# A change to a kernel

A Trainium2 kernel in raw Bass. Each change is traced through the code before it is run; then its result is given, and at the end why.

## The inputs

From the reference program:

~~~python
D_MODEL = 1024
BATCH = 1
SEQ = 1024
DEPTH = 2
DEC_BATCH = 1
DEC_SEQ = 32
PAST_LEN = 512
CHUNK = 64
N_EVEN = (DEPTH + 1) // 2
N_ODD = DEPTH // 2
SSM_WIDTH = D_MODEL // 2
SSM_GROUP = 16
SSM_GROUPS = SSM_WIDTH // SSM_GROUP
SSM_STATE = 64
DT_MIN = 1e-3
DT_MAX = 1e-1
HEAD_DIM = 64
N_HEADS = (D_MODEL // 2) // HEAD_DIM
N_KV_HEADS = 2
GQ = N_HEADS // N_KV_HEADS
WINDOW = 128
WINDOW_CHUNKS = WINDOW // CHUNK
ROPE_THETA = 10000.0
EVEN_IN = SSM_WIDTH + (N_HEADS + 2 * N_KV_HEADS) * HEAD_DIM
CONV_WIDTH = 3
N_MEM = 256
X_HEADS = 4
X_HEAD_DIM = D_MODEL // X_HEADS
D_FF = 2816
EPS = 1e-6
NEG = -1e30
kernel_name = 'hybrid_s5_swa_shortconv_stream_step'
F32 = jnp.float32
~~~

The reference program's inputs, by name, type and shape:

~~~text
x_prompt: float32 [1, 1024, 1024]
x_sample: float32 [1, 32, 1024]
mem_prompt: float32 [1, 256, 1024]
cache_win_k: float32 [1, 1, 128, 2, 64]
cache_win_v: float32 [1, 1, 128, 2, 64]
state_ssm_re: float32 [1, 1, 32, 64]
state_ssm_im: float32 [1, 1, 32, 64]
state_conv_mix: float32 [1, 1, 2, 1024]
state_conv_ffn: float32 [2, 1, 2, 2816]
cache_mem_k: float32 [2, 1, 256, 4, 256]
cache_mem_v: float32 [2, 1, 256, 4, 256]
norm_mix: float32 [2, 1024]
norm_xattn: float32 [2, 1024]
norm_ffn: float32 [2, 1024]
norm_final: float32 [1024]
w_in_even: float32 [1, 1024, 1280]
w_out_even: float32 [1, 1024, 1024]
ssm_a_re: float32 [1, 32, 64]
ssm_a_im: float32 [1, 32, 64]
ssm_log_dt: float32 [1, 32, 64]
ssm_b_re: float32 [1, 32, 64, 16]
ssm_b_im: float32 [1, 32, 64, 16]
ssm_c_re: float32 [1, 32, 16, 64]
ssm_c_im: float32 [1, 32, 16, 64]
ssm_d: float32 [1, 32, 16]
w_glu: float32 [1, 512, 512]
attn_sinks: float32 [1, 8]
w_in_odd: float32 [1, 1024, 3072]
conv_mix_w: float32 [1, 3, 1024]
w_out_odd: float32 [1, 1024, 1024]
xattn_wq: float32 [2, 1024, 1024]
xattn_wkv: float32 [2, 1024, 2048]
xattn_wo: float32 [2, 1024, 1024]
ffn_w_up: float32 [2, 1024, 5632]
ffn_conv_w: float32 [2, 3, 2816]
ffn_w_down: float32 [2, 2816, 1024]
~~~

## The kernel

This version passes the check below. Parts that the changes do not touch are left out, as marked.

~~~python
from contextlib import ExitStack
import numpy as np
import concourse.bass as bass
from concourse import mybir
F32, F32R, I32 = mybir.dt.float32, mybir.dt.float32r, mybir.dt.int32
ALU = mybir.AluOpType
ACT = mybir.ActivationFunctionType
AX = mybir.AxisListType
P = 128
D, KT = 1024, 8
SEQ, DEC = 1024, 32
NCH, CW = 3, 354
TW = NCH * CW
S0 = TW - DEC
F_FF, FT = 2816, 22
NMEM = 256
HEADS = 4
CK, NCK = 8, SEQ // 8
# ... lines 19 to 25 stand in the diff
for _name, _b, _tl in PHASES:
    N0[_name], T0[_name] = _n, _t
    _n, _t = _n + _b, _t + _tl
NBLOCKS, NTILES = _n, _t
NEXT = {a[0]: b[0] for a, b in zip(PHASES, PHASES[1:])}
COLS = {}
# ... lines 32 to 37 left out
NCOL = _c
INP = ["k", "v", "Rk", "u0", "VT", "u1", "u2", "u3", "q0", "q1", "Rq0", "q2", "Rq1", "q3", "Rq2", "Rq3"]
INP_BLOCKS = [x for x in INP if x[0] != "R" and x != "VT"]
class Steps:
    def __init__(self, sem, names):
        self.sem, self.n = sem, len(names)
        self.k = {x: i + 1 for i, x in enumerate(names)}
    def at(self, name, i=0):
        return self.sem, i * self.n + self.k[name]
# ... lines 47 to 55 left out
def build(nc, a):
    with ExitStack() as ctx:
        cursor = [16512]
        def place(name, shape, dt=F32, offset=None):
            size = (4 * int(np.prod(shape[1:])) + 31) // 32 * 32
            if offset is None:
                offset = cursor[0]
                cursor[0] += size
            return nc.alloc_sbuf_tensor_at(name, shape, dt, offset=(offset + 31) // 32 * 32)
        def region(start, limit):
            start = (start + 31) // 32 * 32
            pos = [start]
            def put(name, shape, dt=F32):
                t = place(name, shape, dt, offset=pos[0])
                pos[0] += (4 * int(np.prod(shape[1:])) + 31) // 32 * 32
                assert pos[0] <= limit, (name, pos[0] - limit)
                return t
            return put
        def sem(name):
            return ctx.enter_context(nc.semaphore(name))
        X = place("X", [P, KT, TW])
        xh_off = cursor[0]
        XH = place("XH", [P, KT, TW], F32R)
# ... lines 79 to 90 stand in the diff
        IDENT = place("IDENT", [P, P])
        ONES = place("ONES", [P, P])
        EPSC = place("EPSC", [P, 1])
        RHO8 = place("RHO8", [P, 16])
        SMALL = place("SMALL", [P, 64])
        arena, end = cursor[0], 229344
        put = region(arena, end)
        MR = put("MR", [P, KT, NMEM])
        MH = put("MH", [P, KT, NMEM], F32R)
        ML = put("ML", [P, KT, NMEM], F32R)
# ... lines 101 to 103 left out
        put = region(xh_off, x_end)
        PR, PI = put("PR", [P, 16, 8, 16]), put("PI", [P, 16, 8, 16])
# ... lines 106 to 110 left out
        CR, CI, NCI = put("CR", [P, 16, 16]), put("CI", [P, 16, 16]), put("NCI", [P, 16, 16])
# ... lines 112 to 114 left out
        put = region(hh_off, hh_end)
        ERP, EIP = put("ERP", [P, 16, NCK + 1]), put("EIP", [P, 16, NCK + 1])
        put = region(arena, end)
        UJ = put("UJ", [P, 4, CK, CC])
# ... lines 119 to 147 stand in the diff
        put = region(arena, end)
        SQ = put("SQ", [P, 2, TW])
        XQ = put("XQ", [P, 2, TW])
        KX = put("KX", [P, 2, 2, NMEM])
        VX = put("VX", [P, 2, 2, 2, P])
        PX, PXT, OX = put("PX", [P, 2, NMEM]), put("PXT", [P, 2, 2, P]), put("OX", [P, 2, NMEM])
        NX = put("NX", [P, 3, 4])
        put = region(arena + (2 * 4 * TW + 31) // 32 * 32, end)
# ... lines 156 to 161 left out
        PS = ctx.enter_context(nc.psum_tensor("PS", [P, 8, 512], F32))
        def pset(s):
            return PS[:, 3 * s:3 * s + 3, 0:CW]
        def col(name, j=0, w=1):
            c = COLS[name][0] + j
            return COL[:, c:c + w]
        def tiled(x):
            return x.rearrange("p (c w) -> p c w", c=NCH)
# ... lines 170 to 174 left out
        tile_done = sem("tile_done")
# ... lines 176 to 187 left out
        add = {q: sem(f"add_{q}") for q in ADDS}
        names = []
        for x in INP:
# ... lines 191 to 194 left out
            elif x[0] == "u":
                names += [x, x + "P", x + "S"]
            elif x != "VT":
                names += [x]
        ivec = Steps(sem("inp_vec"), names)
# ... lines 200 to 209 stand in the diff
                        + [s + str(j) for j in four for s in ("sig", "hi")])
        glu_vec = Steps(sem("glu_vec"), ["z"] + [f"bl{j}" for j in four] + [f"gl{j}" for j in four]
                        + [s + str(j) for j in four for s in ("mul", "lo")])
        xv, xa, xp, xld, xz = {}, {}, {}, {}, {}
        for l in (0, 1):
            xv[l] = Steps(sem(f"x{l}_vec"), ["q0", "q1"] + [f"{s}{t}" for k in range(12) for s, t in (
# ... lines 216 to 222 left out
        for l in (0, 1):
            fv[l] = Steps(sem(f"f{l}_vec"), ["gate0", "w0", "st0", "a0", "b0", "c0", "sm0", "hid0", "gate1", "lo0", "w1", "st1",
                                             "a1", "b1", "c1", "sm1", "hid1", "lo1"])
            fa[l] = Steps(sem(f"f{l}_act"), [s + str(e) for e in (0, 1) for s in ("silu", "na", "nb", "hi")])
            fz[l] = sem(f"f{l}_zeroed")
        cv = Steps(sem("c1_vec"), [s + str(e) for e in (0, 1) for s in ("cc", "zc", "w", "st", "a", "b", "c", "cr", "hid", "lo")])
        ca = Steps(sem("c1_act"), [s + str(e) for e in (0, 1) for s in ("na", "nb", "hi")])
        cz = sem("c1_zeroed")
# ... lines 231 to 237 stand in the diff
            def chain(s):
                count = [0]
                def do(ins):
                    count[0] += 1
                    ins.then_inc(s, 1)
                    dv.wait_ge(s, count[0])
                    return count[0]
                do.count = count
                return do
# ... lines 247 to 253 left out
            R = [AS[:, k, :] for k in range(24)]
# ... lines 255 to 261 left out
            def exp(out, x, k, r, p):
# ... lines 263 to 351 left out
            mark["P"] = do(dv.tensor_tensor(PI[:], PI[:], T1[:], ALU.add))
# ... lines 353 to 368 left out
            def last_adds(ph, first_tile, nxt):
                for m in range(KT + 1):
                    if m < KT:
                        dv.wait_ge(tile_done, first_tile + m)
                        dv.wait_ge(add[ph], ADDS[ph] - 2 * KT + m + 1)
                        dv.tensor_tensor(tiled(X[:, m, :]), tiled(X[:, m, :]), pset(m % 2), ALU.add).then_inc(add[ph], 1)
                    if m >= 1 and nxt != "fin":
                        norm_lo(nxt, m - 1)
            dv.wait_ge(kv_copy, 32)
            dv.wait_ge(tile_done, N0["inp"])
# ... lines 379 to 389 left out
            for j, x in enumerate(INP):
                ps = pset(j % 2)
                if x != "VT":
                    dv.wait_ge(tile_done, T0["inp"] + j + 1)
# ... lines 394 to 411 left out
                elif x[0] == "R":
# ... lines 413 to 415 left out
                    dv.tensor_tensor(tiled(dst), ps, tiled(SIN[:]), ALU.mult).then_inc(ivec.sem, 1)
                    dv.wait_ge(*ivec.at(y))
                    dv.tensor_tensor(qr, qr, COS[:], ALU.mult).then_inc(ivec.sem, 1)
                    dv.wait_ge(*ivec.at("cos_" + y))
                    if y == "k":
                        dv.tensor_tensor(KB[:, P:P + SEQ], LNV[:, 0:SEQ], qr[:, 0:SEQ], ALU.add).then_inc(ivec.sem, 1)
# ... lines 422 to 515 stand in the diff
                dv.memset(HH[:, :, SEQ:S0].bitcast(F32), 0.0).then_inc(xz[l], 1)
                dv.memset(HL[:, :, SEQ:S0].bitcast(F32), 0.0).then_inc(xz[l], 1)
                dv.wait_ge(xz[l], 2)
                def head(i, first):
# ... lines 520 to 681 left out
        def _(pe):
# ... lines 683 to 695 left out
            def block_b(n, s, marks, H=HH, L=HL, k0=0):
                pe.wait_ge(w_lo, n + 1)
                for o in range(4):
                    pe.wait_ge(*marks[o])
                    def lhs(k):
                        return (WH[:, s, k * 512 + o * P:k * 512 + (o + 1) * P], WL[:, s, k * 512 + o * P:k * 512 + (o + 1) * P])
                    for k in range(2):
                        wh, wl = lhs(k)
                        for c in range(NCH):
                            mm = mms(PS[:, 3 * (o % 2) + c, 0:CW], wh, wl, chunk(H[:, k0 + k, :], c), chunk(L[:, k0 + k, :], c),
                                     k == 0, k == 1)
                    mm.then_inc(tile_done, 1)
# ... lines 708 to 746 left out
            for q in range(2):
                for t in range(16):
# ... lines 749 to 751 left out
                    mm = pe.matmul(o, PI[r, t].rearrange("p i c -> p (i c)"), NCI[r, t, :], start=False, stop=True, skip_group_check=True)
# ... lines 753 to 756 left out
            for j, x in enumerate(INP):
# ... lines 758 to 760 left out
                if x == "VT":
                    pe.wait_ge(*ivec.at("v"))
                    for t in range(9):
                        w = P if t < 8 else DEC
                        c0 = t * P if t < 8 else S0
                        mm = pe.transpose(PS[0:w, 3 * s + t // 4, (t % 4) * P:(t % 4 + 1) * P], VTT[:, c0:c0 + w], IDENT[:])
                    mm.then_inc(tile_done, 1)
                elif x[0] == "R":
# ... lines 769 to 771 left out
                    for c in range(NCH):
                        mm = pe.matmul(PS[:, 3 * s + c, 0:CW], ROT[:], chunk(QR[:, QSLOT[x[1:]], :], c), start=True, stop=True)
                    mm.then_inc(tile_done, 1)
                else:
                    if j == 0:
                        pe.wait_ge(n_lo["inp"], KT)
                    tile_a(n, n % 2, s)
                    n += 1
# ... lines 780 to 832 stand in the diff
                if g >= 8:
                    pe.wait_ge(ssm_act, g - 7)
                r = slice(64 * q, 64 * q + 64)
# ... lines 836 to 863 stand in the diff
                def head(i, first):
                    for s in (0, 1):
                        pe.wait_ge(w_lo, i * 4 + (n + s + 1))
                        if first:
# ... lines 868 to 879 left out
                    for k in range(12):
                        t = k
                        if t < 9:
# ... lines 883 to 885 left out
                            for d in range(2):
                                mm = pe.matmul(PS[0:nq, t % 2, 0:NMEM], XQ[:, d, c0:c0 + nq], KX[:, st, d, :], start=(d == 0), stop=(d == 1))
# ... lines 888 to 966 left out
                a_tile(n, 0, 0, (add["f0"], 87), wait_x=q)
                a_tile(n + 1, 1, 1, (add["f0"], 88))
# ... lines 969 to 1003 left out
        def _(pool):
# ... lines 1005 to 1016 left out
            def blocks(upto):
                lo, hi = done[0] // 2, upto // 2
                with pool.Fori(lo, hi) as i:
                    for s in (0, 1):
                        lo_block(i * 2 + s, s)
                done[0] = upto
# ... lines 1023 to 1028 stand in the diff
                for b in range(2):
                    for m in range(4):
                        sum_squares(nxt, 4 * b + m)
                    if nxt != "fin":
# ... lines 1033 to 1035 left out
        def _(act):
            def hi_block(n, s):
                act.wait_ge(w_raw[s], (n - s) * 8 + 16)
                act.activation(WH[:, s, :], WR[:, s, :], ACT.Copy).then_inc(w_hi, 1)
            def step(n, s, tiles):
                act.wait_ge(tile_done, tiles)
                hi_block(n + 2, s)
# ... lines 1043 to 1096 left out
            act.dma_start(KB[:, 1152:1280], a["past_k"]).then_inc(mix_ld, 16)
            act.dma_start(VB[:, 9, :], a["past_v"]).then_inc(mix_ld, 16)
            act.wait_ge(ready, 2)
            for m in range(KT):
                norm_tile("inp", m, (x_ld, 16))
# ... lines 1102 to 1108 stand in the diff
                if x == "VT":
                    s = j % 2
                    act.wait_ge(tile_done, T0["inp"] + j + 1)
                    act.wait_ge(zeroed, mark["Z"])
                    act.activation(VB[:, 1:9, :].rearrange("p (b s) c -> p b (s c)", b=2), PS[:, 3 * s:3 * s + 2, :], ACT.Copy).then_inc(iact.sem, 1)
                    act.activation(VB[0:DEC, 10, :], PS[0:DEC, 3 * s + 2, 0:P], ACT.Copy).then_inc(iact.sem, 1)
# ... lines 1115 to 1177 stand in the diff
                act.activation(GY[:, j, S0:TW].rearrange("p (c j) -> p c j", j=CK), UJ[:, j, :, NCK + 1:CC].rearrange("p j c -> p c j"),
# ... lines 1179 to 1184 stand in the diff
                if o:
                    act.wait_ge(*glu_vec.at(f"mul{o - 1}"))
                act.activation(tiled(LNV[:]), pset(o % 2), ACT.Sigmoid).then_inc(glu_act.sem, 1)
# ... lines 1188 to 1194 stand in the diff
                        if whole and m == 6:
                            act.wait_ge(tile_done, whole)
# ... lines 1197 to 1206 stand in the diff
                def loads(h):
                    for st, src in ((0, "memkv"), (1, "smemkv")):
                        act.dma_start(KX[:, st].rearrange("p d m -> p (d m)"), a[src][2 * l][:, bass.ds(h * 512, 512)]).then_inc(xld[l], 16)
                        act.dma_start(VX[:, st].rearrange("p d m e -> p (d m e)"), a[src][2 * l + 1][:, bass.ds(h * 512, 512)]).then_inc(xld[l], 16)
                def head(i, first=False, last=False):
# ... lines 1212 to 1215 left out
                    for k in range(12):
                        t = k
                        if t < 9:
# ... lines 1219 to 1222 left out
                            act.activation(PX[0:nq, t % 2, :], PS[0:nq, t % 2, 0:NMEM], ACT.Exp, bias=NX[0:nq, t % 3, 1:2], scale=1.0 / 16,
                                           accum_out=NX[0:nq, t % 3, 2:3]).then_inc(ac.sem, 1)
# ... lines 1225 to 1322 left out
def _layout(i):
# ... lines 1324 to 1327 left out
    def rows2(w):
        n = w.shape[0]
        return w.reshape(n // 256, 2, P, 2, 512).transpose(0, 3, 2, 1, 4).reshape(-1, P, BLK)
# ... lines 1331 to 1333 left out
    inp = {"k": kblocks(k)[0], "v": kblocks(v)[0]}
    inp.update({f"u{t}": kblocks(u)[t] for t in range(4)})
    inp.update({f"q{t}": kblocks(q)[t] for t in range(4)})
    wg = f["w_glu"][0].reshape(4, P, 2, 256).transpose(2, 1, 0, 3).reshape(2, P, BLK)
    wo = f["w_out_even"][0]
    wo = np.concatenate([wo[:512], wo[512:][pair]])
# ... lines 1340 to 1346 stand in the diff
            aa = a_of(g)
            blocks.append(aa[0])
            if g:
                blocks.extend(down[2 * g - 2:2 * g])
            blocks.extend(aa[1:])
# ... lines 1352 to 1365 left out
    cols = np.zeros((P, NCOL), np.float32)
    def put(name, x):
        c, n = COLS[name]
        cols[:, c:c + n] = x.reshape(P, n)
    for nm, key in (("mix", "norm_mix"), ("x", "norm_xattn"), ("f", "norm_ffn")):
# ... lines 1371 to 1379 left out
    for nm, key in (("a_re", "ssm_a_re"), ("a_im", "ssm_a_im"), ("log_dt", "ssm_log_dt")):
# ... lines 1381 to 1400 left out
    rot = np.zeros((P, P), np.float32)
# ... lines 1402 to 1452 left out
~~~

## The check

Each version is built for the chip and then run in the instruction-level simulator with its race detector on. The run must end, and the outputs must be finite and agree with the reference within bounds. A version can fail by a data race, a semaphore race, a deadlock, NaN or inf, wrong values, a read of memory that it has not written, or a refusal by the build. The simulator fills memory that was never written with NaN and refuses most reads of bytes that still belong to an earlier tile.

## Change 1, to the kernel above

~~~diff
--- before.py
+++ after.py
@@ -19,7 +19,7 @@
 CC = NCK + 1 + DEC // CK
 NEG = -1e30
 BLK = 1024
-PHASES = [("kv", 32, 32), ("inp", 10, 16), ("glu", 2, 4), ("out", 8, 32), ("x0", 16, 40), ("f0", 66, 132),
+PHASES = [("kv", 32, 32), ("inp", 10, 16), ("outb", 4, 16), ("glu", 2, 4), ("outa", 4, 16), ("x0", 16, 40), ("f0", 66, 132),
           ("c1", 32, 56), ("x1", 16, 40), ("f1", 66, 132)]
 N0, T0 = {}, {}
 _n = _t = 0
@@ -79,12 +79,14 @@
         XL = place("XL", [P, KT, TW], F32R)
         x_end = cursor[0]
         WR = place("WR", [P, 2, BLK])
+        wh_off = cursor[0]
         WH = place("WH", [P, 2, BLK], F32R)
         WL = place("WL", [P, 2, BLK], F32R)
         hh_off = cursor[0]
         HH = place("HH", [P, 2, TW], F32R)
         HL = place("HL", [P, 2, TW], F32R)
         hh_end = cursor[0]
+        rstd_off = cursor[0]
         RSTD = place("RSTD", [P, TW])
         LNV = place("LNV", [P, TW])
         COL = place("COL", [P, NCOL])
@@ -119,29 +121,28 @@
         Q = put("Q", [P, 4, TW])
         KB = put("KB", [P, 1408])
         VB = put("VB", [P, 11, P])
-        SMX = put("SMX", [P, 64])
+        SMX = put("SMX", [P, 2, 64])
         MASK = put("MASK", [P, 3, 256])
         ROT = put("ROT", [P, P])
         VTT = put("VTT", [P, TW])
+        QS = put("QS", [P, 4, P])
+        OS = put("OS", [P, 512])
         put = region(hh_off, hh_end)
         COS, SIN = put("COS", [P, TW]), put("SIN", [P, TW])
         QR = put("QR", [P, 2, TW])
+        UG = place("UG", [P, 32, CC], offset=arena)
+        SB = place("SB", [P, 2, 8, 256], offset=wh_off)
+        PT = place("PT", [P, 8, 2, P], offset=rstd_off)
         put = region(xh_off, x_end)
-        UG = put("UG", [P, 32, CC])
-        bt_off = xh_off + 4 * 32 * CC
-        QS, KS, VS = put("QS", [P, 4, P]), put("KS", [P, 256]), put("VS", [P, 2, P])
-        SB = put("SB", [P, 8, 256])
-        PT = put("PT", [P, 8, 2, P])
-        OS = put("OS", [P, 512])
-        put = region(bt_off, x_end)
         BT = put("BT", [P, 2, 16, P])
         ER, EI = put("ER", [P, 16, NCK + 1]), put("EI", [P, 16, NCK + 1])
         HR, HI = put("HR", [P, 16, CC + 1]), put("HI", [P, 16, CC + 1])
-        CM = place("CM", [P, 2, 16, P], offset=bt_off)
-        TM = place("TM", [P, 32, P], offset=arena)
+        TM = put("TM", [P, 32, P])
+        KS = put("KS", [P, 256])
+        CM = place("CM", [P, 2, 16, P], offset=xh_off)
         TMR = place("TMR", [P, CK, 512], offset=hh_off)
         put = region(hh_off, hh_end)
-        S1, S2 = put("S1", [P, 16, NCK]), put("S2", [P, 16, NCK])
+        S1, S2 = put("S1", [P, 16, NCK + DEC // CK]), put("S2", [P, 16, NCK + DEC // CK])
         GY = place("GY", [P, 4, TW], offset=hh_off)
         put = region(arena + 4 * 4 * CK * CC, end)
         GH, GL = put("GH", [P, 4, TW], F32R), put("GL", [P, 4, TW], F32R)
@@ -200,10 +201,16 @@
         iact = Steps(sem("inp_act"), ["VTa", "VTb"])
         zeroed, tm_made = sem("mixer_zeroed"), sem("tm_made")
         mix_ld, uj_out, ug_in = sem("mix_loads"), sem("u_to_dram"), sem("u_by_group")
-        att_act = Steps(sem("att_act"), ["QS", "KS", "VS"] + [f"exp{h}" for h in range(8)] + ["esink", "PTa", "PTb", "YB"])
-        att_vec = Steps(sem("att_vec"), ["s0", "s1", "s2", "s3", "max", "maxs", "neg", "ds", "sum", "rec", "PTc", "PTd", "OS"])
-        att_pe = Steps(sem("att_pe"), ["S", "PTa", "PTb", "PTc", "PTd", "PV", "OT"])
-        ssm_ld, cm_ld, ssm_pe, ssm_vec, ssm_act = (sem("ssm_" + x) for x in ("loads", "cm_load", "pe", "vec", "act"))
+        aa_act = Steps(sem("scores_act"), ["QS", "KS"] + [f"exp{h}" for h in range(8)] + ["esink"])
+        aa_vec = Steps(sem("scores_vec"), ["s0", "s1", "s2", "s3", "max", "maxs", "neg", "ds"])
+        aa_pe = Steps(sem("scores_pe"), ["S"])
+        ab_act = Steps(sem("values_act"), ["PTa", "PTb", "YB"])
+        ab_vec = Steps(sem("values_vec"), ["sum", "rec", "PTc", "PTd", "OS"])
+        ab_pe = Steps(sem("values_pe"), ["PTa", "PTb", "PTc", "PTd", "PV", "OT"])
+        ssm_ld, cm_ld = sem("ssm_loads"), sem("ssm_cm_load")
+        ssm_v, ssm_copy = sem("ssm_v"), sem("ssm_v_copied")
+        ssm_rot, ssm_scan = sem("ssm_rotation"), sem("ssm_scan")
+        ssm_y, ssm_act = sem("ssm_y"), sem("ssm_y_copied")
         y_out, y_in, small_out = sem("y_to_dram"), sem("y_back"), sem("new_state_out")
         four = range(4)
         glu_act = Steps(sem("glu_act"), [f"bh{j}" for j in four] + [s + str(j) for j in four for s in ("gp", "gs", "gh")]
@@ -231,7 +238,7 @@
         st_out = {q: sem(f"{q}_state_out") for q in ("f0", "c1", "f1")}
         outs = sem("outputs")
         fin = sem("fin_y")
-        mark = {}
+        mark = {"H": 26, "S": 30}
         block = ctx.enter_context(nc.Block())
         @block.vector
         def _(dv):
@@ -422,94 +429,87 @@
                         dv.tensor_tensor(KB[:, 1280:1312], LNV[:, S0:TW], qr[:, S0:TW], ALU.add).then_inc(ivec.sem, 1)
                     else:
                         dv.tensor_tensor(dst, dst, qr, ALU.add).then_inc(ivec.sem, 1)
-            def att_tile(i, nq, kind):
-                dv.wait_ge(*att_pe.at("S", i))
-                for b in range(4):
-                    dv.scalar_tensor_tensor(out=SB[0:nq, 2 * b:2 * b + 2, :], in0=PS[0:nq, b, :].rearrange("p (h k) -> p h k", h=2),
-                                            scalar=0.125, in1=MASK[0:nq, kind, :].unsqueeze(1).to_broadcast([nq, 2, 256]),
-                                            op0=ALU.mult, op1=ALU.add).then_inc(att_vec.sem, 1)
-                dv.wait_ge(*att_vec.at("s3", i))
-                dv.tensor_reduce(SMX[0:nq, 0:8], SB[0:nq], AX.X, ALU.max).then_inc(att_vec.sem, 1)
-                dv.wait_ge(*att_vec.at("max", i))
-                dv.tensor_tensor(SMX[0:nq, 0:8], SMX[0:nq, 0:8], col("sink", 0, 8)[0:nq], ALU.max).then_inc(att_vec.sem, 1)
-                dv.wait_ge(*att_vec.at("maxs", i))
-                dv.tensor_scalar(SMX[0:nq, 8:16], SMX[0:nq, 0:8], -1.0, None, ALU.mult).then_inc(att_vec.sem, 1)
-                dv.tensor_tensor(SMX[0:nq, 40:48], col("sink", 0, 8)[0:nq], SMX[0:nq, 0:8], ALU.subtract).then_inc(att_vec.sem, 1)
-                dv.wait_ge(*att_act.at("esink", i))
-                dv.tensor_tensor(SMX[0:nq, 32:40], SMX[0:nq, 16:24], SMX[0:nq, 24:32], ALU.add).then_inc(att_vec.sem, 1)
-                dv.wait_ge(*att_vec.at("sum", i))
-                dv.reciprocal(SMX[0:nq, 48:56], SMX[0:nq, 32:40]).then_inc(att_vec.sem, 1)
-                for b, nm in ((2, "PTc"), (3, "PTd")):
-                    dv.wait_ge(*att_pe.at(nm, i))
-                    dv.tensor_copy(PT[:, 2 * b:2 * b + 2, :, 0:nq],
-                                   PS[:, 4 + b, :].rearrange("p (h k q) -> p h k q", h=2, k=2)[:, :, :, 0:nq]).then_inc(att_vec.sem, 1)
-                dv.wait_ge(*att_pe.at("PV", i))
-                dv.wait_ge(*att_vec.at("rec", i))
-                dv.tensor_tensor(OS[0:nq, :].rearrange("p (j g d) -> p j g d", j=4, g=2), PS[0:nq, 0, :].rearrange("p (j g d) -> p j g d", j=4, g=2),
-                                 SMX[0:nq, 48:56].rearrange("p (g j) -> p j g", g=2).unsqueeze(3).to_broadcast([nq, 4, 2, 64]),
-                                 ALU.mult).then_inc(att_vec.sem, 1)
-            att_tile(0, P, 0)
-            with dv.Fori(1, 8) as i:
-                att_tile(i, P, 1)
-            att_tile(8, DEC, 2)
-            dv.wait_ge(*att_act.at("YB", 8))
-            dv.wait_ge(ssm_ld, 64)
-            do = chain(ssm_vec)
-            do(dv.memset(HR[:, :, 0], 0.0))
-            do(dv.memset(HI[:, :, 0], 0.0))
+            def att(k, s, nq=P, kind=1, values=True, scores=True):
+                j, z, nj = k - 1, 1 - s, P
+                if scores:
+                    dv.wait_ge(*aa_pe.at("S", k))
+                    if not (isinstance(k, int) and k < 2):
+                        dv.wait_ge(*ab_pe.at("PTd", k - 2))
+                    for b in range(4):
+                        dv.scalar_tensor_tensor(out=SB[0:nq, s, 2 * b:2 * b + 2, :], in0=PS[0:nq, b, :].rearrange("p (h k) -> p h k", h=2),
+                                                scalar=0.125, in1=MASK[0:nq, kind, :].unsqueeze(1).to_broadcast([nq, 2, 256]),
+                                                op0=ALU.mult, op1=ALU.add).then_inc(aa_vec.sem, 1)
+                if values:
+                    nj = P if scores else DEC
+                    dv.wait_ge(*aa_act.at("esink", j))
+                    dv.tensor_tensor(SMX[0:nj, z, 32:40], SMX[0:nj, z, 16:24], SMX[0:nj, z, 24:32], ALU.add).then_inc(ab_vec.sem, 1)
+                    dv.wait_ge(*ab_vec.at("sum", j))
+                    dv.reciprocal(SMX[0:nj, z, 48:56], SMX[0:nj, z, 32:40]).then_inc(ab_vec.sem, 1)
+                    for b, nm in ((2, "PTc"), (3, "PTd")):
+                        dv.wait_ge(*ab_pe.at(nm, j))
+                        dv.tensor_copy(PT[:, 2 * b:2 * b + 2, :, 0:nj],
+                                       PS[:, 2 + b, :].rearrange("p (h k q) -> p h k q", h=2, k=2)[:, :, :, 0:nj]).then_inc(ab_vec.sem, 1)
+                if scores:
+                    dv.wait_ge(*aa_vec.at("s3", k))
+                    dv.tensor_reduce(SMX[0:nq, s, 0:8], SB[0:nq, s], AX.X, ALU.max).then_inc(aa_vec.sem, 1)
+                    dv.wait_ge(*aa_vec.at("max", k))
+                    dv.tensor_tensor(SMX[0:nq, s, 0:8], SMX[0:nq, s, 0:8], col("sink", 0, 8)[0:nq], ALU.max).then_inc(aa_vec.sem, 1)
+                    dv.wait_ge(*aa_vec.at("maxs", k))
+                    dv.tensor_scalar(SMX[0:nq, s, 8:16], SMX[0:nq, s, 0:8], -1.0, None, ALU.mult).then_inc(aa_vec.sem, 1)
+                    dv.tensor_tensor(SMX[0:nq, s, 40:48], col("sink", 0, 8)[0:nq], SMX[0:nq, s, 0:8], ALU.subtract).then_inc(aa_vec.sem, 1)
+                if values:
+                    dv.wait_ge(*ab_pe.at("PV", j))
+                    dv.wait_ge(*ab_vec.at("rec", j))
+                    dv.tensor_tensor(OS[0:nj, :].rearrange("p (j g d) -> p j g d", j=4, g=2), PS[0:nj, 6, :].rearrange("p (j g d) -> p j g d", j=4, g=2),
+                                     SMX[0:nj, z, 48:56].rearrange("p (g j) -> p j g", g=2).unsqueeze(3).to_broadcast([nj, 4, 2, 64]),
+                                     ALU.mult).then_inc(ab_vec.sem, 1)
+            att(0, 0, kind=0, values=False)
+            att(1, 1)
+            dv.memset(HR[:, :, 0], 0.0).then_inc(ssm_scan, 1)
+            dv.memset(HI[:, :, 0], 0.0).then_inc(ssm_scan, 1)
             for k in range(32):
-                dv.wait_ge(ssm_pe, k + 1)
-                dv.tensor_copy((HR, HI)[k % 2][:, k // 2, 1:CC + 1], PS[:, k % 8, 0:CC]).then_inc(ssm_vec, 1)
-            do.count[0] += 32
-            dv.wait_ge(ssm_vec, do.count[0])
-            dv.wait_ge(tm_made, 1)
-            mult, plus, sub = ALU.mult, ALU.add, ALU.subtract
+                dv.wait_ge(ssm_v, k + 1)
+                dv.tensor_copy((HR, HI)[k % 2][:, k // 2, 1:CC + 1], PS[:, 4 + k % 4, 0:CC]).then_inc(ssm_copy, 1)
+            with dv.Fori(1, 3) as i:
+                att(i * 2, 0)
+                att(i * 2 + 1, 1)
+            dv.wait_ge(ssm_rot, 12)
             for lo, w, init in ((1, NCK, None), (NCK + 2, DEC // CK, ("h0_re", "h0_im"))):
-                hr, hi = HR[:, :, lo:lo + w], HI[:, :, lo:lo + w]
-                er, ei = ER[:, :, 1:w + 1], EI[:, :, 1:w + 1]
-                s1, s2 = S1[:, :, 0:w], S2[:, :, 0:w]
-                do(dv.tensor_tensor(s1, er, hr, mult))
-                do(dv.tensor_tensor(s2, ei, hi, mult))
-                do(dv.tensor_tensor(s1, s1, s2, plus))
-                do(dv.tensor_tensor(s2, er, hi, mult))
-                do(dv.tensor_tensor(hr, ei, hr, mult))
-                do(dv.tensor_tensor(s2, s2, hr, sub))
                 for t in range(16):
                     for s, h, nm in ((S1, HR, 0), (S2, HI, 1)):
-                        dv.tensor_tensor_scan(h[:, t, lo:lo + w], RHO8[:, t:t + 1].to_broadcast([P, w]), s[:, t, 0:w],
-                                              col(init[nm], t) if init else 0.0, mult, plus).then_inc(ssm_vec, 1)
-                do.count[0] += 32
-                dv.wait_ge(ssm_vec, do.count[0])
-                do(dv.tensor_tensor(s1, er, hr, mult))
-                do(dv.tensor_tensor(s2, ei, hi, mult))
-                do(dv.tensor_tensor(hi, er, hi, mult))
-                do(dv.tensor_tensor(hr, ei, hr, mult))
-                do(dv.tensor_tensor(hi, hi, hr, plus))
-                do(dv.tensor_tensor(hr, s1, s2, sub))
-            do(dv.tensor_copy(HR[:, :, NCK + 1], col("h0_re", 0, 16)))
-            mark["H"] = do(dv.tensor_copy(HI[:, :, NCK + 1], col("h0_im", 0, 16)))
-            for k, (h, c) in enumerate(((HR, NCK), (HI, NCK), (HR, CC), (HI, CC))):
-                mark["S"] = do(dv.tensor_copy(SMALL[:, 16 * k:16 * k + 16], h[:, :, c]))
+                        dv.tensor_tensor_scan(h[:, t, lo:lo + w], RHO8[:, t:t + 1].to_broadcast([P, w]), s[:, t, 0 if init is None else NCK:][:, 0:w],
+                                              col(init[nm], t) if init else 0.0, ALU.mult, ALU.add).then_inc(ssm_scan, 1)
+            att(6, 0)
+            att(7, 1)
+            att(8, 0, nq=DEC, kind=2)
+            att(9, 1, scores=False)
+            dv.wait_ge(*ab_act.at("YB", 8))
+            dv.wait_ge(ssm_rot, mark["S"])
             dv.memset(GY[:, :, SEQ:S0], 0.0).then_inc(glu_vec.sem, 1)
             for j in range(4):
                 dv.wait_ge(*glu_act.at(f"bh{j}"))
-                dv.tensor_tensor(XL[:, 4 + j, :], Q[:, j, :], XH[:, 4 + j, :].bitcast(F32), ALU.subtract).then_inc(glu_vec.sem, 1)
-            for j in range(4):
-                dv.wait_ge(*glu_act.at(f"gh{j}"))
-                dv.tensor_tensor(GL[:, j, :], GY[:, j, :], GH[:, j, :].bitcast(F32), ALU.subtract).then_inc(glu_vec.sem, 1)
+                dv.tensor_tensor(XL[:, j, :], Q[:, j, :], XH[:, j, :].bitcast(F32), ALU.subtract).then_inc(glu_vec.sem, 1)
+            def out_add(c, tile):
+                m = c % KT
+                dv.wait_ge(tile_done, tile)
+                if c >= KT:
+                    dv.wait_ge(add["out"], c - KT + 1)
+                dv.tensor_tensor(tiled(X[:, m, :]), tiled(X[:, m, :]), pset(m % 2), ALU.add).then_inc(add["out"], 1)
+            for c in range(16):
+                out_add(c, T0["outb"] + c + 1)
+                if c in (8, 10, 12, 14):
+                    j = (c - 8) // 2
+                    dv.wait_ge(*glu_act.at(f"gh{j}"))
+                    dv.tensor_tensor(GL[:, j, :], GY[:, j, :], GH[:, j, :].bitcast(F32), ALU.subtract).then_inc(glu_vec.sem, 1)
             for j in range(4):
                 dv.wait_ge(*glu_act.at(f"sig{j}"))
                 dv.wait_ge(*glu_vec.at(f"gl{j}"))
                 dv.tensor_tensor(GY[:, j, :], GY[:, j, :], LNV[:], ALU.mult).then_inc(glu_vec.sem, 1)
                 dv.wait_ge(*glu_act.at(f"hi{j}"))
-                dv.tensor_tensor(XL[:, j, :], GY[:, j, :], XH[:, j, :].bitcast(F32), ALU.subtract).then_inc(glu_vec.sem, 1)
-            for g in range(3):
-                for m in range(KT):
-                    dv.wait_ge(tile_done, T0["out"] + 8 * g + m + 1)
-                    if g:
-                        dv.wait_ge(add["out"], 8 * g - 7 + m)
-                    dv.tensor_tensor(tiled(X[:, m, :]), tiled(X[:, m, :]), pset(m % 2), ALU.add).then_inc(add["out"], 1)
-            last_adds("out", T0["out"] + 25, "x0")
+                dv.tensor_tensor(XL[:, 4 + j, :], GY[:, j, :], XH[:, 4 + j, :].bitcast(F32), ALU.subtract).then_inc(glu_vec.sem, 1)
+            for c in range(16, 24):
+                out_add(c, T0["outa"] + c - 15)
+            last_adds("out", T0["outa"] + 9, "x0")
             def cross(l, prev, nxt):
                 q, v, ac, te = f"x{l}", xv[l], xa[l], xp[l]
                 t0 = T0[q]
@@ -780,53 +780,74 @@
                     if j == 0:
                         norm_total("inp")
             pe.wait_ge(*ivec.at("rot_q3"))
-            def att_tile(i, nq, first=False):
-                pe.wait_ge(*att_act.at("VS", i))
-                if not first:
-                    pe.wait_ge(*att_act.at("YB", i - 1))
-                for g in range(2):
-                    r = slice(64 * g, 64 * g + 64)
-                    for j in range(4):
-                        mm = pe.matmul(PS[0:nq, 2 * g + j // 2, (j % 2) * 256:(j % 2) * 256 + 256], QS[r, j, 0:nq], KS[r, :],
-                                       start=True, stop=True)
-                mm.then_inc(att_pe.sem, 1)
-                pe.wait_ge(*att_act.at("exp7", i))
+            def att(k, s, nq=P, values=True, scores=True, vb=None):
+                j, z, nj = k - 1, 1 - s, P if scores else DEC
+                if scores:
+                    pe.wait_ge(*aa_act.at("KS", k))
+                    if not (isinstance(k, int) and k == 0):
+                        pe.wait_ge(*aa_vec.at("s3", j))
+                    for g in range(2):
+                        r = slice(64 * g, 64 * g + 64)
+                        for h in range(4):
+                            mm = pe.matmul(PS[0:nq, 2 * g + h // 2, (h % 2) * 256:(h % 2) * 256 + 256], QS[r, h, 0:nq], KS[r],
+                                           start=True, stop=True)
+                    mm.then_inc(aa_pe.sem, 1)
+                if not values:
+                    return
+                pe.wait_ge(*aa_act.at("exp7", j))
                 for b in range(4):
+                    if b >= 2:
+                        pe.wait_ge(*ab_act.at(("PTa", "PTb")[b - 2], j))
+                        pe.nop(nofuse=True)
                     for h in (2 * b, 2 * b + 1):
                         for kt in range(2):
-                            mm = pe.transpose(PS[:, 4 + b, ((h % 2) * 2 + kt) * P:((h % 2) * 2 + kt) * P + nq],
-                                              SB[0:nq, h, kt * P:(kt + 1) * P], IDENT[0:nq, 0:nq])
-                    mm.then_inc(att_pe.sem, 1)
-                pe.wait_ge(*att_vec.at("PTd", i))
-                pe.wait_ge(*att_act.at("PTb", i))
+                            mm = pe.transpose(PS[:, 4 + b % 2, ((h % 2) * 2 + kt) * P:((h % 2) * 2 + kt) * P + nj],
+                                              SB[0:nj, z, h, kt * P:(kt + 1) * P], IDENT[0:nj, 0:nj])
+                    mm.then_inc(ab_pe.sem, 1)
+                pe.wait_ge(*ab_vec.at("PTd", j))
                 for h in range(8):
                     for kt in range(2):
-                        mm = pe.matmul(PS[0:nq, 0, (h % 4) * P + (h // 4) * 64:(h % 4) * P + (h // 4) * 64 + 64], PT[:, h, kt, 0:nq], VS[:, kt, (h // 4) * 64:(h // 4) * 64 + 64],
+                        o = (h % 4) * P + (h // 4) * 64
+                        mm = pe.matmul(PS[0:nj, 6, o:o + 64], PT[:, h, kt, 0:nj], vb(kt, slice((h // 4) * 64, (h // 4) * 64 + 64)),
                                        start=(kt == 0), stop=(kt == 1), skip_group_check=True)
-                mm.then_inc(att_pe.sem, 1)
-                pe.wait_ge(*att_vec.at("OS", i))
-                for j in range(4):
-                    mm = pe.transpose(PS[:, 1, j * P:j * P + nq], OS[0:nq, j * P:(j + 1) * P], IDENT[0:nq, 0:nq])
-                mm.then_inc(att_pe.sem, 1)
-            att_tile(0, P, True)
-            with pe.Fori(1, 8) as i:
-                att_tile(i, P)
-            att_tile(8, DEC)
-            pe.wait_ge(*att_act.at("YB", 8))
+                mm.then_inc(ab_pe.sem, 1)
+                pe.wait_ge(*ab_vec.at("OS", j))
+                if not (isinstance(k, int) and k == 1):
+                    pe.wait_ge(*ab_act.at("YB", k - 2))
+                pe.nop(nofuse=True)
+                for c in range(4):
+                    mm = pe.transpose(PS[:, 7, c * P:c * P + nj], OS[0:nj, c * P:(c + 1) * P], IDENT[0:nj, 0:nj])
+                mm.then_inc(ab_pe.sem, 1)
+            def values(k):
+                if isinstance(k, int):
+                    return lambda kt, d: VB[:, k + kt, d]
+                return lambda kt, d: VB[:, bass.ds(k + kt, 1), d].rearrange("p o d -> p (o d)")
+            att(0, 0, values=False)
+            att(1, 1, vb=values(0))
             pe.wait_ge(ssm_ld, 64)
             pe.wait_ge(ug_in, 128)
+            pe.wait_ge(*ab_act.at("YB", 0))
             for t in range(16):
                 for ri in range(2):
                     k = 2 * t + ri
-                    b = k % 8
-                    if k >= 8:
-                        pe.wait_ge(ssm_vec, k - 5)
+                    if k >= 4:
+                        pe.wait_ge(ssm_copy, k - 3)
                     for q in range(2):
-                        mm = pe.matmul(PS[64 * q:64 * q + 64, b, 0:CC], BT[:, ri, t, 64 * q:64 * q + 64], UG[:, 2 * t + q, :],
+                        mm = pe.matmul(PS[64 * q:64 * q + 64, 4 + k % 4, 0:CC], BT[:, ri, t, 64 * q:64 * q + 64], UG[:, 2 * t + q, :],
                                        start=True, stop=True)
-                    mm.then_inc(ssm_pe, 1)
-            pe.wait_ge(ssm_vec, mark["H"])
+                    mm.then_inc(ssm_v, 1)
+            pe.wait_ge(ssm_copy, 32)
+            with pe.Fori(1, 3) as i:
+                att(i * 2, 0, vb=values(i * 2 - 1))
+                att(i * 2 + 1, 1, vb=values(i * 2))
+            att(6, 0, vb=values(5))
+            att(7, 1, vb=values(6))
+            att(8, 0, nq=DEC, vb=values(7))
+            att(9, 1, scores=False, vb=values(9))
+            pe.wait_ge(ssm_rot, mark["H"])
             pe.wait_ge(cm_ld, 16)
+            pe.wait_ge(tm_made, 1)
+            pe.wait_ge(*ab_act.at("YB", 8))
             for g in range(32):
                 t, q = g // 2, g % 2
                 b = g % 8
@@ -836,28 +857,30 @@
                 o = PS[:, b, 0:CC]
                 pe.matmul(o, TM[:, g, :], UG[:, g, :], start=True, stop=False)
                 pe.matmul(o, CM[r, 0, t, :], HR[r, t, 0:CC], start=False, stop=False)
-                pe.matmul(o, CM[r, 1, t, :], HI[r, t, 0:CC], start=False, stop=True).then_inc(ssm_pe, 1)
+                pe.matmul(o, CM[r, 1, t, :], HI[r, t, 0:CC], start=False, stop=True).then_inc(ssm_y, 1)
             pe.wait_ge(ssm_act, 32)
+            pe.wait_ge(*glu_vec.at("bl3"))
+            n = N0["outb"]
+            for b in range(4):
+                block_b(n + b, b % 2, [(add["out"], max(4 * b + o - 1, 1)) if 4 * b + o >= 2 else (ssm_act, 32) for o in range(4)],
+                        H=XH, L=XL, k0=2 * (b // 2))
             n = N0["glu"]
             for o in range(4):
                 s = o // 2
                 if o == 0:
                     pe.wait_ge(*glu_vec.at("gl3"))
-                if o >= 2:
+                if o < 2:
+                    pe.wait_ge(add["out"], 15 + o)
+                else:
                     pe.wait_ge(*glu_act.at(f"sig{o - 2}"))
                 tile_a(n + s, s, o % 2, kt=4, H=GH, L=GL,
                        lhs=lambda k: (WH[:, s, k * 256 + (o % 2) * P:k * 256 + (o % 2) * P + P],
                                       WL[:, s, k * 256 + (o % 2) * P:k * 256 + (o % 2) * P + P]))
-            n = N0["out"]
+            n = N0["outa"]
             pe.wait_ge(*glu_vec.at("lo3"))
-            for g in range(4):
-                for b in range(2):
-                    marks = []
-                    for o in range(4):
-                        c = 8 * g + 4 * b + o
-                        marks.append(glu_act.at(f"sig{2 + c}") if c < 2 else (add["out"], c - 1))
-                    block_b(n, n % 2, marks, H=XH, L=XL, k0=2 * g)
-                    n += 1
+            for b in range(4):
+                block_b(n + b, b % 2, [(add["out"], 16 + 4 * b + o - 1) if 4 * b + o >= 2 else glu_act.at(f"sig{2 + o}") for o in range(4)],
+                        H=XH, L=XL, k0=4 + 2 * (b // 2))
             def cross(l):
                 q = f"x{l}"
                 n = N0[q]
@@ -1023,6 +1046,41 @@
             blocks(N0["inp"] + 2)
             for m in range(KT):
                 sum_squares("inp", m)
+            blocks(N0["outb"])
+            def do(ins):
+                rot[0] += 1
+                ins.then_inc(ssm_rot, 1)
+                pool.wait_ge(ssm_rot, rot[0])
+            rot = [0]
+            segments = ((1, NCK, 0), (NCK + 2, DEC // CK, NCK))
+            pool.wait_ge(tm_made, 1)
+            pool.wait_ge(ssm_copy, 32)
+            for lo, w, so in segments:
+                hr, hi = HR[:, :, lo:lo + w], HI[:, :, lo:lo + w]
+                er, ei = ER[:, :, 1:w + 1], EI[:, :, 1:w + 1]
+                s1, s2 = S1[:, :, so:so + w], S2[:, :, so:so + w]
+                do(pool.tensor_tensor(s1, er, hr, ALU.mult))
+                do(pool.tensor_tensor(s2, ei, hi, ALU.mult))
+                do(pool.tensor_tensor(s1, s1, s2, ALU.add))
+                do(pool.tensor_tensor(s2, er, hi, ALU.mult))
+                do(pool.tensor_tensor(hr, ei, hr, ALU.mult))
+                do(pool.tensor_tensor(s2, s2, hr, ALU.subtract))
+            pool.wait_ge(ssm_scan, 66)
+            for lo, w, so in segments:
+                hr, hi = HR[:, :, lo:lo + w], HI[:, :, lo:lo + w]
+                er, ei = ER[:, :, 1:w + 1], EI[:, :, 1:w + 1]
+                s1, s2 = S1[:, :, so:so + w], S2[:, :, so:so + w]
+                do(pool.tensor_tensor(s1, er, hr, ALU.mult))
+                do(pool.tensor_tensor(s2, ei, hi, ALU.mult))
+                do(pool.tensor_tensor(hi, er, hi, ALU.mult))
+                do(pool.tensor_tensor(hr, ei, hr, ALU.mult))
+                do(pool.tensor_tensor(hi, hi, hr, ALU.add))
+                do(pool.tensor_tensor(hr, s1, s2, ALU.subtract))
+            do(pool.tensor_copy(HR[:, :, NCK + 1], col("h0_re", 0, 16)))
+            do(pool.tensor_copy(HI[:, :, NCK + 1], col("h0_im", 0, 16)))
+            for k, (h, c) in enumerate(((HR, NCK), (HI, NCK), (HR, CC), (HI, CC))):
+                do(pool.tensor_copy(SMALL[:, 16 * k:16 * k + 16], h[:, :, c]))
+            assert rot[0] == mark["S"]
             for ph, nxt in (("out", "x0"), ("x0", "f0"), ("f0", "c1"), ("c1", "x1"), ("x1", "f1"), ("f1", "fin")):
                 start = N0[nxt] if nxt != "fin" else NBLOCKS
                 blocks(start)
@@ -1102,7 +1160,8 @@
             n = N0["inp"]
             for j, x in enumerate(INP):
                 if x in INP_BLOCKS:
-                    step(n, n % 2, T0["inp"] + j + 1)
+                    if n < N0["outb"] - 2:
+                        step(n, n % 2, T0["inp"] + j + 1)
                     n += 1
                 if j == 0:
                     rstd("inp")
@@ -1115,63 +1174,84 @@
                 if x == "q1":
                     act.wait_ge(*ivec.at("u3S"))
                     act.dma_start(a["uj"].rearrange("(t g) c j k -> (g c) t (j k)", g=8), UJ[:].rearrange("p t j c -> p t (j c)")).then_inc(uj_out, 16)
+                if x == "q2":
+                    act.wait_ge(uj_out, 16)
+                    for r in range(CK):
+                        act.dma_start(UG[16 * (7 - r):16 * (7 - r) + 16, :, :],
+                                      a["uj"].rearrange("g c j k -> j c g k")[r]).then_inc(ug_in, 16)
             act.wait_ge(*ivec.at("rot_q3"))
             act.wait_ge(*iact.at("VTb"))
             act.dma_start(a["k_new"][:, 0:P], KB[:, 1024:1152]).then_inc(small_out, 16)
             act.dma_start(a["k_new"][:, P:P + DEC], KB[:, 1280:1312]).then_inc(small_out, 16)
             act.dma_start(a["v_new"][:, 0:P], VTT[:, SEQ - P:SEQ]).then_inc(small_out, 16)
             act.dma_start(a["v_new"][:, P:P + DEC], VTT[:, S0:TW]).then_inc(small_out, 16)
-            act.wait_ge(uj_out, 16)
-            act.wait_ge(tile_done, T0["glu"])
-            for j in range(CK):
-                act.dma_start(UG[16 * (7 - j):16 * (7 - j) + 16, :, :],
-                              a["uj"].rearrange("g c j k -> j c g k")[j]).then_inc(ug_in, 16)
-            def att_tile(i, nq, qc, kc, vb, first=False):
-                if not first:
-                    act.wait_ge(*att_act.at("YB", i - 1))
-                    act.nop(nofuse=True)
-                act.activation(QS[:, :, 0:nq], qc, ACT.Copy).then_inc(att_act.sem, 1)
-                act.activation(KS[:], kc, ACT.Copy).then_inc(att_act.sem, 1)
-                act.activation(VS[:], vb, ACT.Copy).then_inc(att_act.sem, 1)
-                act.wait_ge(*att_vec.at("ds", i))
-                for h in range(8):
-                    act.activation(SB[0:nq, h, :], SB[0:nq, h, :], ACT.Exp, bias=SMX[0:nq, 8 + h:9 + h],
-                                   accum_out=SMX[0:nq, 16 + h:17 + h]).then_inc(att_act.sem, 1)
-                act.activation(SMX[0:nq, 24:32], SMX[0:nq, 40:48], ACT.Exp).then_inc(att_act.sem, 1)
-                for b, nm in enumerate(("PTa", "PTb")):
-                    act.wait_ge(*att_pe.at(nm, i))
-                    act.activation(PT[:, 2 * b:2 * b + 2, :, 0:nq], PS[:, 4 + b, :].rearrange("p (h k q) -> p h k q", h=2, k=2)[:, :, :, 0:nq],
-                                   ACT.Copy).then_inc(att_act.sem, 1)
-                act.wait_ge(*att_pe.at("OT", i))
-                act.nop(nofuse=True)
-                act.activation(qc, PS[:, 1, :].rearrange("p (j q) -> p j q", j=4)[:, :, 0:nq], ACT.Copy).then_inc(att_act.sem, 1)
-            att_tile(0, P, Q[:, :, 0:P], KB[:, 0:256], VB[:, 0:2, :], True)
-            with act.Fori(1, 8) as i:
-                att_tile(i, P, Q[:, :, bass.ds(i * P, P)], KB[:, bass.ds(i * P, 256)], VB[:, bass.ds(i, 2), :])
-            att_tile(8, DEC, Q[:, :, S0:TW], KB[:, 1152:1408], VB[:, 9:11, :])
-            act.wait_ge(*att_act.at("YB", 8))
-            act.wait_ge(small_out, 64)
+            act.wait_ge(tile_done, T0["outb"])
             for t, nm in ((BT, "bt"), (ER, "er"), (EI, "ei"), (TMR, "tm")):
                 act.dma_start(t[:], a[nm]).then_inc(ssm_ld, 16)
+            def queries(k, nq=P):
+                cols = slice(S0, TW) if isinstance(k, int) and k == 8 else slice(k * P, k * P + P) if isinstance(k, int) else bass.ds(k * P, P)
+                return Q[:, :, cols]
+            def stage(k, nq=P):
+                if not (isinstance(k, int) and k == 0):
+                    act.wait_ge(*aa_pe.at("S", k - 1))
+                    act.nop(nofuse=True)
+                act.activation(QS[:, :, 0:nq], queries(k), ACT.Copy).then_inc(aa_act.sem, 1)
+                act.activation(KS[:], KB[:, 1152:1408] if nq < P else KB[:, k * P:k * P + 256] if isinstance(k, int) else KB[:, bass.ds(k * P, 256)],
+                               ACT.Copy).then_inc(aa_act.sem, 1)
+            def att(k, s, nq=P, values=True, scores=True, then=P):
+                j, z, nj = k - 1, 1 - s, P if scores else DEC
+                if values:
+                    for b, nm in enumerate(("PTa", "PTb")):
+                        act.wait_ge(*ab_pe.at(nm, j))
+                        act.activation(PT[:, 2 * b:2 * b + 2, :, 0:nj], PS[:, 4 + b, :].rearrange("p (h k q) -> p h k q", h=2, k=2)[:, :, :, 0:nj],
+                                       ACT.Copy).then_inc(ab_act.sem, 1)
+                if then:
+                    stage(k + 1, then)
+                if scores:
+                    act.wait_ge(*aa_vec.at("ds", k))
+                    for h in range(8):
+                        act.activation(SB[0:nq, s, h, :], SB[0:nq, s, h, :], ACT.Exp, bias=SMX[0:nq, s, 8 + h:9 + h],
+                                       accum_out=SMX[0:nq, s, 16 + h:17 + h]).then_inc(aa_act.sem, 1)
+                    act.activation(SMX[0:nq, s, 24:32], SMX[0:nq, s, 40:48], ACT.Exp).then_inc(aa_act.sem, 1)
+                if values:
+                    act.wait_ge(*ab_pe.at("OT", j))
+                    act.nop(nofuse=True)
+                    act.activation(Q[:, :, S0:TW] if not scores else queries(j), PS[:, 7, :].rearrange("p (j q) -> p j q", j=4)[:, :, 0:nj],
+                                   ACT.Copy).then_inc(ab_act.sem, 1)
+            stage(0)
+            att(0, 0, values=False)
+            att(1, 1)
             act.wait_ge(ssm_ld, 64)
             act.activation(TM[:].rearrange("p g (j h) -> p j g h", j=CK), TMR[:].rearrange("p j (g h) -> p j g h", g=32),
                            ACT.Copy).then_inc(tm_made, 1)
-            act.wait_ge(ssm_pe, 32)
+            act.wait_ge(ssm_v, 32)
             act.dma_start(CM[:].rearrange("p r t m -> p r (t m)"), a["cm"]).then_inc(cm_ld, 16)
+            with act.Fori(1, 3) as i:
+                att(i * 2, 0)
+                att(i * 2 + 1, 1)
+            att(6, 0)
+            att(7, 1, then=DEC)
+            att(8, 0, nq=DEC, then=0)
+            att(9, 1, scores=False, then=0)
+            act.wait_ge(small_out, 64)
+            act.wait_ge(*ab_pe.at("PTd", 8))
+            for s in (0, 1):
+                hi_block(N0["outb"] + s, s)
             for g in range(32):
-                act.wait_ge(ssm_pe, 33 + g)
+                act.wait_ge(ssm_y, 1 + g)
                 act.activation(UG[:, g, :], PS[:, g % 8, 0:CC], ACT.Copy).then_inc(ssm_act, 1)
             act.wait_ge(ssm_act, 32)
             for j in range(CK):
                 act.dma_start(a["yj"].rearrange("g c j k -> j c g k")[j], UG[16 * j:16 * j + 16, :, :]).then_inc(y_out, 16)
-            act.wait_ge(ssm_vec, mark["S"])
+            act.wait_ge(ssm_rot, mark["S"])
+            for j in range(4):
+                act.activation(XH[:, j, :], Q[:, j, :], ACT.Copy).then_inc(glu_act.sem, 1)
             act.dma_start(a["ssm_new"], SMALL[:]).then_inc(small_out, 16)
             act.wait_ge(y_out, 16 * CK)
             act.dma_start(UJ[:].rearrange("p t j c -> p t (j c)"), a["yj"].rearrange("(t g) c j k -> (g c) t (j k)", g=8)).then_inc(y_in, 16)
-            for j in range(4):
-                act.activation(XH[:, 4 + j, :], Q[:, j, :], ACT.Copy).then_inc(glu_act.sem, 1)
             act.wait_ge(*glu_vec.at("bl3"))
             act.wait_ge(y_in, 16)
+            n = N0["outb"]
             for j in range(4):
                 act.activation(GY[:, j, 0:SEQ].rearrange("p (c j) -> p c j", j=CK), UJ[:, j, :, 0:NCK].rearrange("p j c -> p c j"),
                                ACT.Gelu_apprx_tanh).then_inc(glu_act.sem, 1)
@@ -1179,6 +1259,10 @@
                                ACT.Gelu_apprx_tanh).then_inc(glu_act.sem, 1)
                 act.wait_ge(*glu_act.at(f"gs{j}"))
                 act.activation(GH[:, j, :], GY[:, j, :], ACT.Copy).then_inc(glu_act.sem, 1)
+                if j % 2:
+                    step(n + j // 2, j // 2, T0["outb"] + 4 * (j // 2) + 4)
+            for b in (2, 3):
+                step(n + b, b % 2, T0["outb"] + 4 * b + 4)
             n = N0["glu"]
             for o in range(4):
                 act.wait_ge(tile_done, T0["glu"] + o + 1)
@@ -1188,7 +1272,7 @@
                 if o % 2:
                     step(n + o // 2, o // 2, T0["glu"] + o + 1)
                 act.wait_ge(*glu_vec.at(f"mul{o}"))
-                act.activation(XH[:, o, :], GY[:, o, :], ACT.Copy).then_inc(glu_act.sem, 1)
+                act.activation(XH[:, 4 + o, :], GY[:, o, :], ACT.Copy).then_inc(glu_act.sem, 1)
             def last_norm(ph, n, t, nxt, whole=None):
                 for b in range(2):
                     for m in range(4 * b, 4 * b + 4):
@@ -1197,10 +1281,10 @@
                         norm_tile(nxt, m, (add[ph], ADDS[ph] - KT + m + 1))
                     if nxt != "fin":
                         step(n + b, b, t + 4 * b + 4)
-            n, t = N0["out"], T0["out"]
-            for b in range(6):
+            n, t = N0["outa"], T0["outa"]
+            for b in range(2):
                 step(n + b, b % 2, t + 4 * b + 4)
-            last_norm("out", n + 6, t + 24, "x0", whole=T0["x0"])
+            last_norm("out", n + 2, t + 8, "x0", whole=T0["x0"])
             def cross(l, nxt):
                 q, v, ac, te = f"x{l}", xv[l], xa[l], xp[l]
                 n, t0 = N0[q], T0[q]
@@ -1340,7 +1424,8 @@
     blocks = []
     for l in (0, 1):
         blocks += list(kblocks(f["xattn_wkv"][l]))
-    blocks += [inp[x] for x in INP_BLOCKS] + list(wg) + list(rows2(wo))
+    wo = list(rows2(wo))
+    blocks += [inp[x] for x in INP_BLOCKS] + wo[4:] + list(wg) + wo[:4]
     def skewed(a_of, na, down, groups):
         down = list(rows2(down))
         for g in range(groups):
~~~

### Trace

1. The diff, in order.
- PHASES: "out" becomes "outb" (4 blocks, 16 tiles) before "glu" and "outa" (4, 16) after it.
- Placement: SB (two slots) over WH/WL, PT over RSTD/LNV, UG over UJ, TM and KS in the XH/XL region, QS and OS in the arena, CM over BT, S1/S2 widened, VS dropped.
- Semaphores: att_* split into aa_* and ab_*, and the ssm semaphores split.
- mark: constants H=26, S=30.
- DVE: two-tile attention pipeline, scans only, out_add.
- PE: pipelined attention, ssm_v in banks 4-7, V read straight from VB, outb before glu.
- Pool: takes the state rotations.
- ACT: UG loads at q2, early ssm loads, stage(k+1) before the exps of k, XH halves swapped.
- Host: wo blocks reordered.

2. Phase counts. N0: outb 42, glu 46, outa 48, x0 52. T0: outb 48, glu 64, outa 68, x0 84. The block total stays 10 and the tile total 36 after inp. `wo[4:] + list(wg) + wo[:4]` sends the attention rows first. XH[0:4] now holds Q (k0 = 0, 2) and XH[4:8] the GLU result (k0 = 4, 6), which agrees.

3. Space in XH/XL (67968 bytes): BT 16384, ER+EI 16512, HR+HI 17152, TM 16384, KS 1024, total 67456. It fits. S1+S2 are 2·8448 = 16896 of 17024. SB 16384 equals WH+WL. PT 8192 lies inside RSTD+LNV, 8512. Arena: UJ 17024, Q 16992, KB 5632, VB 5632, SMX 512, MASK 3072, ROT 512, VTT 4256, QS 2048, OS 2048 = 57728. Arena starts at 169952 plus COL, so 59392 minus COL is free. COL may take 1664 bytes (416 columns); NCOL is left out, so this sum stays open.

4. Overlays. UG equals UJ in size; its loads follow `act.wait_ge(uj_out, 16)`, and uj_out itself follows u3S. BT, ER, EI and TMR load after rot_q3 and `act.wait_ge(tile_done, T0["outb"])`, so the XH, COS and QR readers are finished. CM overwrites BT after ssm_v 32. Pool writes S1 over TMR only after tm_made. ACT skips hi_block past block 41 (`if n < N0["outb"] - 2`), so WH/WL are idle while SB lives there. hi_block(42) follows PTd 8, and Pool's WL writes follow w_hi. These close.

5. aa_act has 11 names per tile, QS, KS, exp0-7, esink. Does the issue order match? ACT runs stage(0) (counts 1, 2), then att(0) runs stage(1) (3, 4) before the exps (5 to 12) and esink (13). In general exp7 of k lands at 11k+12 and esink at 11k+13, while `at("exp7", k)` is 11k+10 and `at("esink", k)` is 11k+11. So PE's exp7 wait for tile 0 passes at 10, after exp5, and DVE's esink wait passes at 11, after exp6. Suspicion: PE transposes or DVE sums early.

6. Following that. PE's att(1) first executes `pe.wait_ge(*aa_act.at("KS", k))`, which is 11·1+2 = 13, and 13 is the real esink of tile 0. In general KS k = 11(k-1)+13, exactly esink of j. DVE's att(k) first waits S k, which PE raises only after that wait. Both engines are therefore behind esink j before they touch SB or SMX of j. Tail: att(8, then=0) stages nothing, so 90 increments precede it, exp7 is 98 and esink 99; att(9, scores=False) waits 98 and 99. The suspicion closes there. QS and KS of tile k are early enough, since their own counts are 11(k-1)+3 and +4.

7. Does that later wait deadlock? ACT reaches esink j after PTa/PTb of j-1, S j and ds j. DVE issues ds j after PTc/PTd of j-1 and before its PV wait. PE raises S j, PTa-PTd of j-1 without needing esink j. No cycle. PE's OT wait on YB j-1 is met by ACT's att(j), whose last input is PE's OT j-1.

8. Slots and banks, tile k=4 (s=0). SB[0] is rewritten after PTd 2. Banks 0-3 are rewritten after s3 3. Bank 4 holds b=0, ACT copies it (PTa), then b=2 after the PTa wait, DVE copies with `PS[:, 2 + b, :]`, b=2 giving bank 4. Bank 5 likewise with PTb. The next tile's b=0 comes after PTd j. Bank 6 is guarded by OS, bank 7 by `ab_act.at("YB", k - 2)`. PT is rewritten after the next PTa, which follows PV on PE. OS is rewritten after PV j, behind OT j-1. SMX[z] is read before the next write through ds. No same-bank overlap remains, which the Trainium skill's page on PSUM would count as an error.

9. V operand: att(k) uses values(k-1), and att(9) uses values(9), VB blocks 9 and 10, matching the decode case. In the loop the operand is `VB[:, bass.ds(k + kt, 1), d]`. ACT puts a nop between a register-valued wait and a register-addressed activation; PE has none between `ab_vec.at("PTd", j)` and this matmul. Whether the builder minds is not shown, so it stays a risk.

10. State path. ssm_v uses banks 4-7 after YB 0, with reuse after ssm_copy k-3. ssm_scan: 2 memsets + 2·32 scans = 66, Pool's wait. ssm_rot: 12, then 24, 26 after the h0 copies, 30 after the four SMALL copies; the marks agree. Pool touches only SBUF, and its `do` waits on each result. ER/EI reach Pool through ACT's ssm_ld wait before tm_made. The decode part of S1 is read at NCK on both sides. Pool needs ssm_copy 32 and tm_made, both before ACT's and DVE's loop; DVE's ssm_rot 12 wait closes.

11. y and output. PE's y matmuls wait H, cm_ld, tm_made and YB 8. XH over CM/ER is written after ssm_act 32 and ssm_rot S; XL over HR/TM after bh. GH covers Q after bl3. UJ is rewritten after y_out 128.

12. outb: c=2 waits add 1, c=15 waits add 14; glu tiles 0 and 1 wait add 15 and 16; outa c'=2 waits 17. last_adds first waits 32-16+1 = 17. DVE takes gh0 after c=8 and gl3 after c=14, and PE's glu waits gl3. ACT's step at j=1 needs tile 52, which, besides ssm_act 32 and bl3, both already passed by ACT, needs only block 42 and add 2, so no cycle. hi blocks run 44, 45, 46, 47, then 48, 49, 50, 51, 52 in order. WR counts for block 42: 352 = 22 loads of 16.

13. Weighing: no fault is established. The riskiest access is DVE's sum of SMX behind a wait two counts too low, and `pe.wait_ge(*aa_act.at("KS", k))` closes it. Open are the unseen NCOL against 416 columns, PE's register-addressed V operand, and left-out lines that may name "out". The forecast is that it passes.

Verdict before the run: it passes the check (chance of passing: 75 in 100).

### Result

The version passed the check.

## Why change 1 passed

A near version failed with a data race:

~~~text
RaceCondition: Single-core race (core 0)
WRITE(GY_117) without proper synchronization with prior op READ(S1_115) which is Pool instruction #89, but this WRITE is only synchronized with Pool instructions through #83.
Prior Instruction I-11238 :  PL TensorTensor wait:S[ssm_rotation]>=17 out=[dt.float32@HR_109_set+1:[[2144, 128], [134, 16], [1, 128]]] in=[dt.float32@S1_115_set:[[2112, 128], [132, 16], [1, 128]], dt.float32@S2_116_set:[[2112, 128], [132, 16], [1, 128]]] op=AluOpType.subtract  update:S[ssm_rotation]++1
Current Instruction I-984 : DVE Memset wait:S[values_act]>=27 out=[dt.float32@GY_117_set+1024:[[4248, 128], [1062, 4], [1, 6]]] mode=Const constant=0  update:S[glu_vec]++1
~~~

From that version to this one:

~~~diff
--- before.py
+++ after.py
@@ -485,4 +485,5 @@
             att(9, 1, scores=False)
             dv.wait_ge(*ab_act.at("YB", 8))
+            dv.wait_ge(ssm_rot, mark["S"])
             dv.memset(GY[:, :, SEQ:S0], 0.0).then_inc(glu_vec.sem, 1)
             for j in range(4):
@@ -1243,7 +1244,7 @@
             for j in range(CK):
                 act.dma_start(a["yj"].rearrange("g c j k -> j c g k")[j], UG[16 * j:16 * j + 16, :, :]).then_inc(y_out, 16)
+            act.wait_ge(ssm_rot, mark["S"])
             for j in range(4):
                 act.activation(XH[:, j, :], Q[:, j, :], ACT.Copy).then_inc(glu_act.sem, 1)
-            act.wait_ge(ssm_rot, mark["S"])
             act.dma_start(a["ssm_new"], SMALL[:]).then_inc(small_out, 16)
             act.wait_ge(y_out, 16 * CK)
~~~

The easiest place to break was the zeroing of GY's gap, `dv.memset(GY[:, :, SEQ:S0], 0.0)`. GY and S1/S2 both start at `hh_off`. The gap columns start at elements 1024, 2086, 3148 and 4210 of a partition row. S1 fills elements 0 to 2111 and S2 fills 2112 to 4223, so all four pieces land in them. The change moves the rotations to Pool, whose second half still reads S1 and S2 in `do(pool.tensor_tensor(hr, s1, s2, ALU.subtract))`.

The near version waited only for `ab_act.at("YB", 8)`, which is `values_act>=27` (3·8+3). Attention needs no late rotation. DVE's last tie to Pool was `dv.wait_ge(ssm_rot, 12)`. The message agrees: DVE is synchronized through Pool #83, the 12th rotation. The prior read is #89, which waits for 17 and so is the 18th, the main segment's subtraction.

The added `dv.wait_ge(ssm_rot, mark["S"])` waits for 30, after every Pool read of S1, S2, HR and HI. By the code it also orders DVE's later XL writes over HR and HI after the four SMALL copies; no run shows that pair failing. The deciding rule is in the message: a write over another engine's read needs a wait that covers that read.

On a chip. No chip run of this version is shown, and a pass in the simulator leaves that open.

The trace in hindsight. Step 13 decided it, but its riskiest access was SMX behind the low `esink` wait. Step 6 closes that soundly: `KS` of k is 11k+2, and esink of k-1 lands at 11(k-1)+13, the same number. The pair that broke in the near version, GY's memset over S1/S2, was never tested: step 4 treats S1 only over TMR, and step 11 checks XH, XL, GH and UJ. Step 10's count of 30 would have closed it.

Step 4's "Pool's WL writes follow w_hi" and step 12's ADDS of 32 rest on left-out lines. The pass settles for the builder and simulator the doubts about COL's size, the register-addressed V operand of step 9 and left-out uses of "out".

To carry over. When part of a computation moves to another engine, list every later write that overlays its scratch buffers and check that each writer waits for the moved work's last read, since the old engine's own waits on that work no longer cover it.
